# A change to a kernel

A Trainium2 kernel in Tile. Each change is traced through the code before it is run; then its result is given, and at the end why.

## The inputs

From the reference program:

~~~python
D_MODEL = 2048
BATCH = 1
SEQ = 256
DEPTH = 2
MIX_WIDTH = D_MODEL
DN_HEADS = 8
DN_HEAD_DIM = (MIX_WIDTH // 2) // DN_HEADS
DN_WIDTH = DN_HEADS * DN_HEAD_DIM
CONV_K = 4
CHUNK = 64
AT_HEAD_DIM = 64
AT_Q_HEADS = (MIX_WIDTH - DN_WIDTH) // AT_HEAD_DIM
AT_KV_HEADS = 2
AT_WIDTH = AT_Q_HEADS * AT_HEAD_DIM
AT_KV_WIDTH = AT_KV_HEADS * AT_HEAD_DIM
WINDOW = 128
ROPE_THETA = 10000.0
COL_SIZES = (3 * DN_WIDTH, DN_WIDTH, DN_HEADS, DN_HEADS, AT_WIDTH, AT_KV_WIDTH, AT_KV_WIDTH)
IN_COLS = 3 * DN_WIDTH + DN_WIDTH + 2 * DN_HEADS + AT_WIDTH + 2 * AT_KV_WIDTH
FFN_DIM = ((8 * D_MODEL + 3 * 256 - 1) // (3 * 256)) * 256
N_MOD = 6
EPS = 1e-6
kernel_name = "hybrid_deltanet_swa_sink_adaln_block"
_drawn_inputs = setup_inputs
def setup_inputs(seed: int = 0) -> dict:
    key = jax.random.key(seed)
    ks = jax.random.split(key, 20)
    f32 = jnp.float32
    nrm = lambda k, shp, s: jax.random.normal(k, shp, f32) * s
    return {
        "x": nrm(ks[0], (BATCH, SEQ, D_MODEL), 1.0),
        "c": nrm(ks[1], (BATCH, D_MODEL), 1.0),
        "ln_mix": 1.0 + nrm(ks[2], (DEPTH, D_MODEL), 0.02),
        "ln_ffn": 1.0 + nrm(ks[3], (DEPTH, D_MODEL), 0.02),
        "w_ada": nrm(ks[4], (DEPTH, D_MODEL, N_MOD * D_MODEL), D_MODEL ** -0.5),
        "b_ada": nrm(ks[5], (DEPTH, N_MOD * D_MODEL), 0.02),
        "w_in": nrm(ks[6], (DEPTH, D_MODEL, IN_COLS), D_MODEL ** -0.5),
        "dn_conv_w": nrm(ks[7], (DEPTH, CONV_K, 3 * DN_WIDTH), CONV_K ** -0.5),
        "dn_a_log": jnp.log(jax.random.uniform(ks[8], (DEPTH, DN_HEADS), f32, 1.0, 16.0)),
        "dn_dt_bias": jnp.log(jnp.expm1(jax.random.uniform(ks[9], (DEPTH, DN_HEADS), f32, 0.001, 0.1))),
        "dn_norm_w": 1.0 + nrm(ks[10], (DEPTH, DN_HEAD_DIM), 0.02),
        "attn_sinks": nrm(ks[11], (DEPTH, AT_Q_HEADS), 0.5),
        "w_out": nrm(ks[12], (DEPTH, MIX_WIDTH, D_MODEL), MIX_WIDTH ** -0.5),
        "w_gate_up": nrm(ks[13], (DEPTH, D_MODEL, 2 * FFN_DIM), D_MODEL ** -0.5),
        "w_down": nrm(ks[14], (DEPTH, FFN_DIM, D_MODEL), FFN_DIM ** -0.5),
        "ln_final": 1.0 + nrm(ks[15], (D_MODEL,), 0.02),
    }
def setup_inputs(seed=0):
    import zlib
    import numpy as np
    out = dict(_drawn_inputs(seed))
    spreads = {}
    factors = {'ln_mix': 3.748,
     'ln_ffn': 3.098,
     'dn_norm_w': 6.136,
     'attn_sinks': 42.515,
     'ln_final': 7.824}
    for name, (base, spread) in spreads.items():
        noise = np.random.default_rng([zlib.crc32(name.encode()), seed]).standard_normal(out[name].shape)
        drawn = base * np.exp(spread * noise) if base else spread * noise
        out[name] = __import__('jax').numpy.asarray(drawn.astype(out[name].dtype))
    for name, factor in factors.items():
        out[name] = (out[name] * factor).astype(out[name].dtype)
    return out
~~~

## The kernel

This version passes the check below. Parts that the changes do not touch are left out, as marked.

~~~python
import numpy as np
import concourse.bass as bass
import concourse.tile as tile
from concourse import mybir
F32 = mybir.dt.float32
F32R = mybir.dt.float32r
AF = mybir.ActivationFunctionType
ALU = mybir.AluOpType
PSUM = bass.MemoryType.PSUM
D, T, L, H, NH, FT = 2048, 256, 2, 8, 16, 44
KT = D // 128
NF, NB = 22, 2
EPS = 1e-6
NACT, NMID = 30, 8
NEG = -1e30
AHEAD, BATCH = 2, 4
JOBS = [("ak", 0), ("av", 0)] + [("aq", h) for h in range(AHEAD)]
for _h in range(BATCH):
    JOBS += [("k", _h), ("q", _h)] + [("aq", AHEAD + _h // 2)] * (_h % 2)
for _h in range(H):
    JOBS += [("v", _h), ("z", _h)]
    for _n in range(BATCH, H):
        if _n - BATCH == _h:
            JOBS += [("k", _n), ("q", _n), ("aq", _n)]
EARLY = [(kind, h) for kind, h in JOBS if kind in ("ak", "av", "aq", "k", "q") or (kind == "v" and h < 2)]
TILES = EARLY + [job for job in JOBS if job not in EARLY]
GROUPS = ((0, 2), (2, 4), (4, 6), (6, 10), (10, 16))
FIRST = 10
COLS = (1, 0, 2, 4)
ROWS = [(0, m) for m in (2, 4, 3, 5) if m not in COLS] + [(1, m) for m in (1, 0, 2, 4, 3, 5)]
class Cols:
    def __init__(self):
        self.n, self.at = 0, {}
    def add(self, name, n):
        self.at[name] = (self.n, n)
        self.n += n
CONST = Cols()
for _n, _w in (
    ("ident", 128), ("triX", 256), ("sel", 8), ("ls", 128), ("amask", 256), ("cos", 256), ("sin", 256),
    ("own", 128), ("id16", 16), ("bm", 8), ("m16", 8),
):
    CONST.add(_n, _w)
PAR = Cols()
PAR.add("ln_final", 16)
for _l in range(L):
    for _n, _w in (("ln_mix", 16), ("ln_ffn", 16), ("conv", 96), ("norm_w", 1), ("sink", 16), ("a_log", 8), ("dt", 8)):
        PAR.add(f"{_n}{_l}", _w)
def constants():
    p = np.arange(128)[:, None]
    j = np.arange(128)[None, :]
    out = {"sel": p % 32 == np.arange(8)[None, :], "ident": p == j, "triX": np.concatenate([j >= p, np.ones((128, 128))], 1), "ls": p > j}
    own = np.where(j <= p, 0.0, NEG)
    out["amask"] = np.concatenate([np.where(j > p, 0.0, NEG), own], 1)
    inv = 10000.0 ** (-np.arange(32, dtype=np.float32) * np.float32(2.0) / np.float32(64))
    ang = np.arange(T, dtype=np.float32)[None, :] * inv.astype(np.float32)[np.arange(128) % 32][:, None]
    out["cos"] = np.cos(ang.astype(np.float64))
    out["sin"] = np.sin(ang.astype(np.float64)) * np.where(p % 64 < 32, -1.0, 1.0)
    b16 = p // 16 == np.arange(128)[None, :] // 16
    out["own"], out["bm"] = -1.0 * (b16 & (p < j)), b16[:, ::16]
    out["id16"] = p % 16 == np.arange(16)[None, :]
    n = np.arange(8)[None, :] % 4
    out["m16"] = -1.0 * ((p // 32 == n) & (p // 16 % 2 == 1))
    return np.concatenate([np.asarray(out[k], np.float32) for k in CONST.at], 1)
P_, D_, A_, G_, N_ = "tensor", "vector", "scalar", "gpsimd", None
class Timed:
    PRICE = {"vector": (95, 1.07), "scalar": (125, 0.83), "gpsimd": (120, 2.3)}
    def __init__(self, nc):
        self.nc, self.floor, self.end, self.count = nc, 0, 0, 0
        self.form = None
        self.clock = {e: 0 for e in ("tensor", "vector", "scalar", "gpsimd")}
        for e in self.clock:
            setattr(self, e, Engine(self, e))
        self.loads = 0
    def dma(self, out, in_, after=0):
        n = 4
        for d in out.shape:
            n *= d
        self.loads = max(self.loads, self.clock["tensor"], after) + n / 350
        self.nc.sync.dma_start(out=out, in_=in_)
        return self.loads + 2000
    def carry(self, out, in_):
        self.nc.sync.dma_start(out=out, in_=in_)
        self.count += 1
        self.end = max(self.end, self.floor)
    def price(self, e, op, a, k):
# ... lines 86 to 100 left out
        t = first + rest * n
        for name in ("scalar", "scalar1", "scalar2", "bias", "scale"):
            if not isinstance(k.get(name, 0.0), (int, float, type(None))):
                t += 65
# ... lines 105 to 109 left out
    def charge(self, e, op, a, k):
        t = max(self.clock[e], self.floor) + self.price(e, op, a, k)
        self.clock[e] = t
        self.end = max(self.end, t)
        self.count += 1
class Engine:
    def __init__(self, timed, name):
        self.timed, self.name, self.real = timed, name, getattr(timed.nc, name)
    def __getattr__(self, op):
        f = getattr(self.real, op)
        def call(*a, **k):
            self.timed.charge(self.name, op, a, k)
            return f(*a, **k)
        return call
class Held:
    def __init__(self, ap, drop):
        self.ap, self.drop = ap, drop
JOIN = 4, 2
HEADS = {"pm": 3, "psm": 5}, {"w3": 5, "B": 6, "z": 3, "dn": 2, "ry": 2}
FFN = {"pr": 2, "psm": 4}, {"mid": NMID}
START = HEADS[0], {"ry": 1, "wx": 8}
STAGE_TOO = {"ak", "vT", "U", "W", "V", "dy", "av", "junk", "yn", "qi", "ui", "uc", "mc", "hi", "y16", "wy"}
class Build:
    def __init__(self, nc, sb, tc):
        self.nc, self.sb, self.tc = nc, sb, tc
        self.k = self.stage = 0
        self.st = self.ps = None
        self.tiles = self.banks = {}
        self.free = {"act": NACT, "cv": 4, "do": 2, "th": 2, "kq": 3, "n2": 6}
        self.free["head"] = 2
        self.total = dict(self.free)
    def lay(self, stage):
        banks, tiles = stage or ({}, {})
        same = banks is self.banks
        for tag in list(self.tiles) + list(self.banks) * (not same):
            assert self.free.pop(tag) == self.total.pop(tag), tag
        for pool in (self.st, self.ps)[: 1 if same else 2]:
            if pool is not None:
                pool.__exit__(None, None, None)
        self.tiles, self.mine = tiles, set(tiles) | STAGE_TOO
        self.free.update(tiles)
        self.total.update(tiles)
        if stage:
            self.st = self.tc.tile_pool(name=f"st{self.stage}", bufs=1)
            self.stp = self.st.__enter__()
        if not same:
            self.banks = banks
            self.free.update(banks)
            self.total.update(banks)
            if stage:
                self.ps = self.tc.tile_pool(name=f"ps{self.stage}", bufs=1, space=PSUM)
                self.pool = self.ps.__enter__()
        self.stage += 1
    def take(self, tag, phase, n=1):
        while self.free[tag] < n:
            yield N_
        self.free[tag] -= n
        yield phase
    def give(self, tag, n=1):
        self.free[tag] += n
        assert self.free[tag] <= self.total[tag], tag
    def t(self, tag, shape, dt=F32, bufs=None):
        self.k += 1
        pool = self.stp if tag in self.mine else self.sb
        return pool.tile(shape, dt, tag=tag, name=f"{tag}_{self.k}", bufs=self.total.get(tag, bufs))
    def bank(self, tag="psm"):
        self.k += 1
        n = 1024 if tag == "pr" else 512
        return self.pool.tile([128, n], F32, tag=tag, name=f"{tag}_{self.k}", bufs=self.total[tag])
class Steps:
    HOP, SLACK = 300, 600
    def __init__(self, nc):
        self.nc, self.live, self.pump, self.idle = nc, [], lambda: None, lambda: None
    def add(self, gen, rank=1, phase=N_):
        self.live.append([gen, phase, self.now() + self.HOP, rank])
    def start(self, gen, rank):
        nc = self.nc
        nc.floor, nc.end = self.now(), 0
        phase = next(gen)
        self.live.append([gen, phase, nc.end + self.HOP, rank])
        nc.floor = 0
    def now(self):
        return self.nc.clock["tensor"]
    def room(self, engine, slack=SLACK):
        return self.nc.clock[engine] <= self.now() + slack
# ... lines 195 to 210 left out
    def tick(self):
        self.run((P_, N_))
        self.pump()
        self.run((D_, A_, G_, N_))
        self.idle()
    def wait(self):
        n = self.nc.count
        self.tick()
        if self.nc.count == n:
            self.nc.clock["tensor"] += 100
            self.stuck += 1
            assert self.stuck < 10000
        else:
            self.stuck = 0
    stuck = 0
    def grab(self, b, tag):
        while not b.free[tag]:
            self.wait()
        b.free[tag] -= 1
    def drain(self):
        while self.live:
            self.wait()
class Weights:
    AHEAD, SPLIT, BUFS = 6, 5, 4
    def __init__(self, b):
        self.b, self.nc = b, b.nc
        self.units, self.parts, self.marks = [], [], {}
        self.loaded = self.nsplit = self.p = 0
        self.tiles, self.freed, self.ready, self.cur = {}, {}, {}, []
        self.tags = {}
    def add(self, src, n):
        u = len(self.units)
        self.units.append((src, n))
        self.parts += [(u, lo, min(n, lo + 4)) for lo in range(0, n, 4)]
    def mark(self, name):
        self.marks[name] = len(self.units)
    def tile(self, src):
        for u in range(2):
            self.add(src[:, u * 1024 : u * 1024 + 1024], 8)
    def across(self, src, lo, hi):
        self.add(src[:, :, lo * 128 : hi * 128].rearrange("i p c -> p i c"), src.shape[0] * (hi - lo))
    def quad(self, pairs):
        for lo in range(0, KT, 4):
            for src in pairs:
                self.across(src, lo, lo + 4)
    def unit(self):
        return self.parts[min(self.p, len(self.parts) - 1)][0]
    def tag(self, u):
        return "wy" if u < self.marks["mix0"] and u % 2 else "w"
    def room(self):
        u = self.loaded
        return sum(self.tag(v) == self.tag(u) for v in self.tiles) < self.BUFS
    def load(self, upto):
        while self.loaded < min(upto, len(self.units)) and self.room():
            u = self.loaded
            src, n = self.units[u]
            tag = self.tag(u)
            before = self.tags.setdefault(tag, [])
            before.append(u)
            w = self.b.t(tag, [128, 1024], bufs=self.BUFS)
            to = w[:, : n * 128]
            if len(src.shape) == 3:
                to = to.rearrange("p (i c) -> p i c", i=src.shape[1])
            freed = self.freed.get(before[-1 - self.BUFS], 0) if len(before) > self.BUFS else 0
            self.tiles[u] = (w, self.nc.dma(to, src, freed))
            self.loaded += 1
    def split(self, upto, force=True):
        nc, b = self.nc, self.b
        while self.nsplit < min(upto, len(self.parts)):
# ... lines 280 to 306 left out
    def here(self):
        u = self.unit()
        return (
            self.cur or self.p in self.ready or (u < self.loaded and self.tiles[u][1] <= self.nc.clock["tensor"])
        )
    def part(self):
        self.split(self.p + 1)
        self.p += 1
        return self.ready.pop(self.p - 1)
    def block(self):
        if not self.cur:
            self.cur = self.part()
        return self.cur.pop(0)
def trunk(tc, xT, bada, c, c_col, par, con, w_in, w_ba, w_ada0, w_ada, w_out, w_gu, w_dn, out):
    nc = Timed(tc.nc)
    with (
        tc.tile_pool(name="sb", bufs=1) as sb,
        tc.manual_schedule(),
    ):
        b = Build(nc, sb, tc)
        b.lay(START)
        S = Steps(nc)
        pr = b.t("par", [128, PAR.n])
        cn = b.t("con", [128, CONST.n])
        x = b.t("x", [128, KT, T])
        cs = b.t("cs", [128, D])
        cc = b.t("cc", [128, KT])
        mod = b.t("mod", [128, L, 96])
        def wide(a):
            return CONST.at[a][0]
        nc.dma(cc, c_col)
        nc.gpsimd.memset(cs[:, 0 : KT * 32 + 32], 0.0)
        nc.dma(mod, bada)
        nc.dma(pr, par)
        nc.dma(cn[:, : wide("ls")], con[:, : wide("ls")])
        x_at = [nc.dma(x[:, lo : lo + 4, :], xT[:, lo : lo + 4, :]) for lo in range(0, KT, 4)]
        def P(name, lo=0, hi=None):
            a, n = PAR.at[name]
            return pr[:, a + lo : a + (n if hi is None else hi)]
        def C(name):
            a, n = CONST.at[name]
            return cn[:, a : a + n]
        ident, triX, ls = C("ident"), C("triX"), C("ls")
        tri, ones = triX[:, 0:128], triX[:, 128:256]
        one = ones[:, 0:1]
        half_c = b.t("halfc", [128, 2, 2])
        nc.vector.memset(half_c[:, 0, :], 0.5)
        nc.vector.memset(half_c[:, 1, :], -0.5)
        W = Weights(b)
        for l in range(L):
            if l == 0:
                for lo, hi in GROUPS[:-1]:
                    n = 8 // (hi - lo)
                    for i in range(0, len(EARLY), n):
                        W.across(w_in[0, i : i + n], lo, hi)
            W.mark(f"mix{l}")
            if l > 0:
                W.quad([w_in[l, 0:2], w_in[l, 2:4]])
            for job in JOBS[4:] if l else JOBS:
# ... lines 366 to 368 left out
                else:
                    W.tile(src)
# ... lines 371 to 375 left out
            for nb in range(NB):
                for f in range(2 if nb == 0 else 0, NF):
                    for g in range(2):
                        W.tile(w_gu[l, nb * NF + f, g])
# ... lines 380 to 385 left out
        class Ada:
            BUFS = 3
            def __init__(self):
                self.todo = [(0, m, j, i) for j in range(8) for m in (1, 0) for i in range(4)]
                self.first = len(self.todo)
                self.todo += [(0, m, j, i) for m in COLS[2:] for j in range(8) for i in range(4)]
                self.cols = len(self.todo)
                self.todo += [(l, m, k, i) for l, m in ROWS for k in range(KT) for i in range(2)]
                self.last = {it[:2]: n + 1 for n, it in enumerate(self.todo)}
                self.nload = self.nstart = self.ndone = self.force = 0
                self.tiles, self.sums, self.freed, self.have = {}, {}, {}, set()
                self.busy, self.groups, self.ready = [False, False], 0, False
                self.due = [(64, W.marks["mix0"])] + [
                    (n, W.marks[at] - 6)
                    for n, at in (
                        (135, "out0"), (162, "ffn0"), (192, "down0"), (345, "mix1"), (345, "out1"), (352, "ffn1"), (384, "down1")
                    )
                ]
                self.quiet = [W.marks[at] for at in ("ffn0", "mix1", "ffn1", "end")]
            def want(self, u):
                lo_n, lo_u = self.due[0]
                for n, uu in self.due[1:]:
                    if u < uu:
                        return lo_n + int((n - lo_n) * max(0, u - lo_u) / (uu - lo_u) + 0.999)
                    lo_n, lo_u = n, uu
                return lo_n
            def room(self):
                n = self.nload - self.ndone
                return n < (b.total["wx"] if self.nload < self.first else self.BUFS)
            def load(self):
                l, m, k, i = self.todo[self.nload]
                early = self.nload < self.first
                w = b.t("wx" if early else "wada", [128, 1024], bufs=self.BUFS)
                n = self.nload - (b.total["wx"] if early else self.BUFS)
                if self.nload < self.cols:
                    src = w_ada0[COLS.index(m), k, i]
                else:
                    src = w_ada[ROWS.index((l, m)), k][:, i * 1024 : i * 1024 + 1024]
                self.tiles[self.nload] = (w, nc.dma(w, src, self.freed.get(n, 0)))
                self.nload += 1
# ... lines 426 to 473 left out
            def finish(self, m, j, size, to, half):
# ... lines 475 to 492 left out
                self.have.update((0, m, k) for k in range(2 * j, 2 * (j + size)))
            def rows(self, n):
                l, m, k, i = self.todo[n]
                w, _ = self.tiles.pop(n)
# ... lines 497 to 518 left out
            def through(self, l, m):
                self.force = self.last[l, m]
                while not all((l, m, k) in self.have for k in range(KT)):
                    S.wait()
            def loads(self, u):
                n = min(max(self.want(u + 3), self.force), len(self.todo))
                while self.nload < n and self.room():
                    self.load()
            def step(self):
                u = W.unit()
                hush = any(at - 3 <= u <= at for at in self.quiet)
                while self.ready and self.nstart < self.nload and self.tiles[self.nstart][1] <= S.now():
# ... lines 531 to 537 left out
                    self.nstart += 1
                    S.start(self.rows(n), 1)
        ada = Ada()
        first, na, nw = [], 0, 0
        for n, upto in zip([0] + [len(EARLY) * (hi - lo) // 8 for lo, hi in GROUPS[:-1]], [hi for _, hi in GROUPS]):
            m = upto * 4 - na
            both = [((i + 1) / m, 0, na + i + 1) for i in range(m)] + [((i + 0.5) / n, 1, nw + i + 1) for i in range(n)]
            first += [e[1:] for e in sorted(both)]
            na, nw = na + m, nw + n
        first.insert(40, (2, 0))
        w_of = {}
        def load_ba(l):
            b.free["kq"] -= 1
            w_of[l] = b.t("kq", [128, KT, 32])
            nc.dma(w_of[l], w_ba[l])
        def pump():
            while first:
                kind, n = first[0]
                if kind == 0 and ada.room():
                    ada.load()
                elif kind == 1 and W.room():
                    W.load(n)
                elif kind == 2 and b.free["kq"]:
                    load_ba(0)
                    nc.dma(cn[:, wide("ls") :], con[:, wide("ls") :])
                else:
                    break
                first.pop(0)
            u = W.unit()
            if not first:
                W.load(u + W.AHEAD + 1)
                ada.loads(u)
            W.split(W.p + W.SPLIT, force=False)
        def M(l, m, lo=0, hi=16):
            return mod[:, l, m * 16 + lo : m * 16 + hi]
        def mm3(q, w, a, first, last):
            wh, wl, nc.floor = w
            nc.tensor.matmul(q, wh, a[:, 0, :], start=first, stop=False)
            nc.tensor.matmul(q, wh, a[:, 1, :], start=False, stop=False)
            nc.tensor.matmul(q, wl, a[:, 0, :], start=False, stop=last)
            nc.floor = 0
        def mm2(q, w, a, first, last):
            wh, wl, nc.floor = w
            nc.tensor.matmul(q, wh, a.rearrange("p a c -> p (a c)"), start=first, stop=False)
            nc.tensor.matmul(q[:, 0:T], wl, a[:, 0, :], start=False, stop=last)
            nc.floor = 0
        def into(q, mm, acts, lo, hi):
            for k in range(lo, hi):
                S.tick()
                while acts[k] is None or not W.here():
                    S.wait()
                mm(q, W.block(), acts[k], k == lo, k == hi - 1)
        def gemm(acts, lo=0, hi=None, tag="pm"):
            S.grab(b, tag)
            q = b.bank(tag)[:, 0:T]
            into(q, mm3, acts, lo, len(acts) if hi is None else hi)
            return Held(q, lambda: b.give(tag))
        def gemm_two(acts, lo=0, hi=None, tag="pm"):
            S.grab(b, tag)
            q = b.bank(tag)
            into(q, mm2, acts, lo, len(acts) if hi is None else hi)
            return Held(q, lambda: b.give(tag))
        def gemm_pair(acts):
            S.grab(b, "pr")
            q = b.bank("pr")
            for i in range(2):
                into(q[:, i * 512 : i * 512 + 512], mm2, acts, 0, KT)
            return Held(q, lambda: b.give("pr"))
        def quad(mm, qs, make):
            for k, a in enumerate(make()):
                if k % 4 == 0:
                    ws = [W.part() for _ in range(4)]
                for i in range(4):
                    mm(qs[i], ws[i][k % 4], a, k == 0, k == KT - 1)
                W.load(W.unit() + W.AHEAD + 1)
                W.split(W.p + 1 + k % 4)
        def gemm_quad(make):
            tags = ("pm", "pm", "psm", "psm")
            for tag in tags:
                S.grab(b, tag)
            qs = [Held(b.bank(tag)[:, 0:T], lambda tag=tag: b.give(tag)) for tag in tags]
            quad(mm3, [q.ap for q in qs], make)
            return qs
        def pair_quad(make):
            for _ in range(2):
                S.grab(b, "pr")
            qs = [Held(b.bank("pr"), lambda: b.give("pr")) for _ in range(2)]
            quad(mm2, [q.ap[:, i * 512 : i * 512 + 512] for q in qs for i in range(2)], make)
            return qs
        def act_tile(tag="act"):
            return b.t(tag, [128, 2, T], F32R)
        def split_act(src, outs, at, tag="act"):
            yield from b.take(tag, A_)
            a = act_tile(tag)
            nc.scalar.copy(out=a[:, 0, :], in_=src)
            yield D_
            nc.vector.tensor_tensor(out=a[:, 1, :], in0=src, in1=a[:, 0, :].bitcast(F32), op=ALU.subtract)
            outs[at] = a
        def power(out, in_, which):
            nc.gpsimd.tensor_tensor(out=out, in0=in_, in1=half_c[:, which, :], op=ALU.pow)
# ... lines 638 to 657 left out
        def rms(key):
            S.grab(b, "psm")
            q = b.bank()
            for tb in range(2):
                for i, s in enumerate(sums[key]):
                    nc.tensor.matmul(
                        q[:, tb : tb + 1], s[:, tb * 128 : (tb + 1) * 128], one, start=i == 0, stop=i == 1
                    )
            b.give("th")
            b.give("psm")
            return rms_row([q[:, 0:2]])
# ... lines 669 to 696 left out
                def scaled(k):
                    y = b.t("cv", [128, T])
                    nc.vector.scalar_tensor_tensor(
                        out=y, in0=x[:, k, :], scalar=g[:, k : k + 1], in1=rb.ap, op0=ALU.mult, op1=ALU.mult
                    )
                    ys.append(y)
# ... lines 703 to 781 left out
        def partial(i):
            if i // 2 not in slots:
                assert b.free["act"]
                b.free["act"] -= 1
                slots[i // 2] = [b.t("act", [128, 2, T]), 2]
            return slots[i // 2][0][:, i % 2, :]
        def drop_partial(i):
            slots[i // 2][1] -= 1
            if not slots[i // 2][1]:
                del slots[i // 2]
                b.give("act")
        def keep(q, i, begin):
            to = partial(i)
            eng = D_ if not begin or nc.clock["vector"] < nc.clock["scalar"] else A_
            yield eng
            if not begin:
                nc.vector.tensor_tensor(out=to, in0=q.ap, in1=to, op=ALU.add)
            elif eng == A_:
                nc.scalar.copy(out=to, in_=q.ap)
            else:
                nc.vector.tensor_copy(out=to, in_=q.ap)
            q.drop()
        def added(q, i, then):
            to = partial(i)
            yield D_
            nc.vector.tensor_tensor(out=to, in0=q.ap, in1=to, op=ALU.add)
            q.drop()
            yield from then(Held(to, lambda: drop_partial(i)))
        def betas(l, hs, got):
# ... lines 811 to 839 left out
            beta = b.t("beta", [128, 2, 8], bufs=2)
            nc.scalar.activation(out=beta, in_=ba[:, :, 0:8], func=AF.Tanh, scale=0.5)
            na = b.t("nega", [128, 8], bufs=1)
            nc.scalar.activation(out=na, in_=P(f"a_log{l}"), func=AF.Exp)
            v, u, s, s2, y = (b.t(n, [128, 2, 8], bufs=1) for n in ("sp_v", "sp_u", "sp_s", "sp_s2", "sp_y"))
            yield D_
# ... lines 846 to 848 left out
            yield A_
            nc.scalar.activation(out=u, in_=u, func=AF.Exp, scale=-1.0)
            yield D_
            nc.vector.tensor_scalar(out=beta, in0=beta, scalar1=0.5, scalar2=0.5, op0=ALU.mult, op1=ALU.add)
            nc.vector.tensor_scalar(out=na, in0=na, scalar1=-1.0, scalar2=None, op0=ALU.mult)
            yield D_
            nc.vector.tensor_scalar(out=s, in0=u, scalar1=2.0, scalar2=None, op0=ALU.add)
            nc.vector.reciprocal(out=s, in_=s)
            nc.vector.tensor_tensor(out=s, in0=s, in1=u, op=ALU.mult)
            nc.vector.tensor_tensor(out=s2, in0=s, in1=s, op=ALU.mult)
            nc.vector.tensor_scalar(out=y, in0=s2, scalar1=2.0 / 15, scalar2=2.0 / 13, op0=ALU.mult, op1=ALU.add)
            for n in (11, 9, 7, 5, 3, 1):
                nc.vector.tensor_tensor(out=y, in0=y, in1=s2, op=ALU.mult)
                nc.vector.tensor_scalar(out=y, in0=y, scalar1=2.0 / n, scalar2=None, op0=ALU.add)
                if n in (9, 5):
                    yield D_
            nc.vector.tensor_tensor(out=y, in0=y, in1=s, op=ALU.mult)
            g = b.t("g", [128, 2, 8], bufs=2)
            nc.vector.scalar_tensor_tensor(out=g, in0=v, scalar=0.0, in1=y, op0=ALU.max, op1=ALU.add)
            for tb in range(2):
                nc.vector.tensor_tensor(out=g[:, tb, :], in0=g[:, tb, :], in1=na, op=ALU.mult)
            got += [beta, g]
        def rope(q, res):
            yield from b.take("cv", N_)
            yield from b.take("ry", A_)
            xs = b.t("cv", [128, T])
            y = b.t("ry", [128, T])
            for i in range(4):
                nc.scalar.copy(out=xs[i * 32 : i * 32 + 32, :], in_=q.ap[(i ^ 1) * 32 : (i ^ 1) * 32 + 32, :])
                if i == 1:
                    yield A_
            yield D_
            nc.vector.tensor_tensor(out=y, in0=q.ap, in1=C("cos"), op=ALU.mult)
            q.drop()
            yield G_
            nc.gpsimd.tensor_tensor(out=xs, in0=xs, in1=C("sin"), op=ALU.mult)
            yield D_
            nc.vector.tensor_tensor(out=y, in0=y, in1=xs, op=ALU.add)
            b.give("cv")
            res.append(y)
        def kv_heads(l, kvq, got):
            while len(kvq) < 2:
                yield N_
            qk, qv = kvq
            yield from b.take("cv", A_)
            vT = b.t("cv", [128, T])
            nc.scalar.copy(out=vT, in_=qv.ap)
            qv.drop()
            res = []
            yield from rope(qk, res)
            k = res[0]
            yield from b.take("psm", P_)
            v = b.t("av", [128, 2, 128], bufs=1)
            q = b.bank()
            for tb in range(2):
                nc.tensor.transpose(q[:, tb * 128 : tb * 128 + 128], vT[:, tb * 128 : tb * 128 + 128], ident)
            b.give("cv")
            yield A_
            kks = []
            for n in range(2):
                kk = b.t("ak", [128, T], bufs=2)
                for hh in range(2):
                    nc.scalar.copy(out=kk[hh * 64 : hh * 64 + 64, :], in_=k[n * 64 : n * 64 + 64, :])
                kks.append(kk)
            b.give("ry")
            yield D_
            nc.vector.tensor_copy(out=v.rearrange("p a c -> p (a c)"), in_=q[:, 0:256])
            b.give("psm")
            ns = b.t("nsink", [128, 16], bufs=2)
            nc.vector.tensor_scalar(out=ns, in0=P(f"sink{l}"), scalar1=-1.0, scalar2=None, op0=ALU.mult)
            got += kks + [v, ns]
        SPANS = ((0, 0, 128), (1, 128, 384))
        def attention(l, j, q, kv, outs):
            while len(kv) < 4:
                yield N_
            res = []
            yield from rope(q, res)
            while j and outs[j - 1] is None:
                yield N_
            yield from b.take("psm", P_, 2)
            q = res[0]
            kk, v, ns = kv[j // 4], kv[2], kv[3]
            vh = v[:, :, (j // 4) * 64 : (j // 4) * 64 + 64]
            ss, sms = [b.bank() for _ in range(2)], []
            for lo, hi, k0, k1 in ((0, 128, 0, 128), (128, 384, 0, 256)):
                for hh in range(2):
                    at = slice(hh * 64, hh * 64 + 64)
                    c0 = min(lo, 128)
                    nc.tensor.matmul(ss[hh][:, lo:hi], q[at, c0 : c0 + 128], kk[at, k0:k1], start=True, stop=True)
            b.give("ry")
            for hh in range(2):
                yield from b.take("w3", D_)
                h, s = 2 * j + hh, ss[hh]
                sm = b.t("w3", [128, 384])
                mx = b.t("amx", [128, 2], bufs=2)
                for tb, lo, hi in SPANS:
                    ma = C("amask")[:, 128:256] if tb == 0 else C("amask")
                    nc.vector.tensor_tensor_reduce(
                        out=sm[:, lo:hi], in0=s[:, lo:hi], in1=ma, scale=1.0, scalar=-3e38,
                        op0=ALU.add, op1=ALU.max, accum_out=mx[:, tb : tb + 1],
                    )
# ... lines 950 to 999 left out
        def twice_silu(out, y):
            yield from b.take("th", A_)
            th = b.t("th", [128, T])
            nc.scalar.activation(out=th, in_=y, func=AF.Tanh, scale=0.5)
            yield D_
            nc.vector.scalar_tensor_tensor(out=out, in0=th, scalar=1.0, in1=y, op0=ALU.add, op1=ALU.mult)
            b.give("th")
        def conv_silu(l, out, q, ct, st, name):
            cw = P(f"conv{l}", ct * 4, ct * 4 + 4)
            yield from b.take("cv", A_)
            y = b.t("cv", [128, T])
            nc.scalar.activation(out=y, in_=q.ap, func=AF.Copy, scale=cw[:, 3:4])
            for d in (1, 2, 3):
                yield D_
# ... lines 1014 to 1018 left out
            yield from twice_silu(out, y)
            b.give("cv")
            st[name] = out
        def gate(q, st):
            yield from b.take("z", N_)
            z = b.t("z", [128, T])
            yield from twice_silu(z, q.ap)
            q.drop()
            st["z"] = z
        def pairs(ap, s):
            return ap.rearrange("p (m two b) -> p m two b", two=2, b=s)
        def scores(l, h, st, bt):
            while len(st["bg"]) < 2:
                yield N_
            beta, g = st["bg"]
            yield from b.take("w3", G_)
            gt = b.t("w3", [128, 384])
            nc.gpsimd.tensor_tensor(out=gt[:, 0:256], in0=triX, in1=g[:, 0, h : h + 1].to_broadcast([128, 256]), op=ALU.mult)
            nc.gpsimd.tensor_tensor(out=gt[:, 256:384], in0=tri, in1=g[:, 1, h : h + 1].to_broadcast([128, 128]), op=ALU.mult)
            yield from b.take("psm", P_)
            qe = b.bank()
            nc.tensor.matmul(qe[:, 0:256], ls, gt[:, 0:256], start=True, stop=False)
            nc.tensor.matmul(qe[:, 128:256], ones, gt[:, 256:384], start=False, stop=True)
            nc.tensor.matmul(qe[:, 256:384], ls, gt[:, 256:384], start=True, stop=True)
            b.give("w3")
            yield from b.take("w3", A_)
            E = b.t("w3", [128, 384])
            nc.scalar.activation(out=E, in_=qe[:, 0:384], func=AF.Exp)
            b.give("psm")
            yield G_
            ed = E.rearrange("p (a c) -> p a c", c=128)
            for i in (0, 2):
                nc.gpsimd.affine_select(
                    out=ed[:, i, :], in_=ed[:, i, :], pattern=[[1, 128]], compare_op=ALU.is_ge, fill=0.0,
                    base=0, channel_multiplier=-1,
                )
            while "q" not in st or "k" not in st:
                yield N_
            yield from b.take("B", N_)
            yield from b.take("cv", A_)
            kq = st["kq"]
            sq = b.t("cv", [128, T])
            nc.scalar.activation(out=sq, in_=kq[:, 1, :], func=AF.Square)
            yield from b.take("psm", P_, 2)
            g1, g2 = b.bank(), b.bank()
            kqf = kq.rearrange("p a c -> p (a c)")
            nc.tensor.matmul(g1, kq[:, 0, 0:128], kqf, start=True, stop=True)
            nc.tensor.matmul(g2[:, 0:256], kq[:, 0, 128:256], kq[:, :, 128:256], start=True, stop=True)
            for tb in range(2):
                nc.tensor.matmul(g2[:, 256 + tb : 257 + tb], sq[:, tb * 128 : tb * 128 + 128], one, start=True, stop=True)
            b.give("kq")
            b.give("cv")
            yield D_
            sk = b.t("sk", [128, 2], bufs=2)
            junk = b.t("junk", [128, 128], bufs=2)
            for tb, src in ((0, g1[:, 0:128]), (1, g2[:, 0:128])):
                nc.vector.tensor_tensor_reduce(
                    out=junk, in0=src, in1=ident, scale=1.0, scalar=4 * EPS, op0=ALU.mult, op1=ALU.add,
                    accum_out=sk[:, tb : tb + 1],
                )
            sc = b.t("sc", [128, 2], bufs=2)
            nc.vector.reciprocal(out=sc, in_=sk)
            nc.vector.tensor_tensor(out=sc, in0=sc, in1=beta[:, :, h], op=ALU.mult)
            B = b.t("B", [128, 2, 384])
            nc.vector.scalar_tensor_tensor(
# ... lines 1084 to 1113 left out
            if bt["n"] == BATCH:
                S.add(inverses(bt, bt["ui"]), 0)
        def inverses(bt, ui):
            yield A_
            qi = b.t("qi", [64, 272], bufs=1)
# ... lines 1119 to 1125 left out
            nc.vector.tensor_copy(out=ui[:, 1:256:34], in_=qi[:, 1:256:34])
            def parts(of, n):
                t = 8 // n
                v = of.rearrange("p (t r) -> p t r", t=t)[:, :, 0 : 2 * n * 16].rearrange("p t (i c) -> p t i c", c=16)
                return lambda i, j: v[:, :, i * n : i * n + n, j * n : j * n + n]
# ... lines 1131 to 1166 left out
        def delta(l, h, st, bt, y16, outs):
# ... lines 1168 to 1171 left out
            MT = B[:, 0, :]
            MT3 = MT.rearrange("p (a c) -> p a c", a=3)
            U = b.t("U", [128, 256], bufs=2)
# ... lines 1175 to 1275 left out
            V = b.t("V", [128, 2, 128], bufs=2)
# ... lines 1277 to 1301 left out
            I = B[:, 1, :]
# ... lines 1303 to 1343 left out
        def swiglu(q, mids, f):
# ... lines 1345 to 1352 left out
            sg = b.t("th", [128, T])
            nc.scalar.activation(out=sg, in_=gu[:, 0, :], func=AF.Silu)
            yield D_
            md = gu[:, 1, :]
# ... lines 1357 to 1365 left out
        th = b.t("th", [128, KT])
        nc.scalar.activation(out=th, in_=cc, func=AF.Tanh, scale=0.5)
        nc.vector.tensor_scalar(out=th, in0=th, scalar1=0.5, scalar2=0.5, op0=ALU.mult, op1=ALU.add)
        nc.vector.tensor_tensor(out=cs[:, 31 : KT * 32 : 32], in0=th, in1=cc, op=ALU.mult)
        S.pump, S.idle = pump, ada.step
        hs = [None] * KT
        S.grab(b, "psm")
        S.add(ada.products(), 0)
        S.add(first_normed(x_at, P("ln_mix0"), hs), 0)
        for g, (lo, hi) in enumerate(GROUPS[:-1]):
            for i in range(len(EARLY)):
                S.add(keep(gemm(hs, lo, hi, "pm" if i % 8 < 3 else "psm"), i, g == 0))
        while None in hs or ada.ndone < ada.first or first:
            S.wait()
        b.lay(HEADS)
        for l in range(L):
            kvq, kv, bgs = [], [], []
            four = {}
            if l > 0:
                load_ba(l)
                hs, make = normed(f"m{l}", P(f"ln_mix{l}"), l, 0, 1)
                four = dict(zip(JOBS, gemm_quad(make)))
            def project(kind, h, then, rank=1):
                if (kind, h) in four:
                    S.add(then(four[kind, h]), rank)
                elif l == 0 and (kind, h) in EARLY:
                    i = TILES.index((kind, h))
                    S.add(added(gemm(hs, *GROUPS[-1]), i, then), rank)
                else:
                    S.add(then(gemm(hs)), rank)
            def put(q):
                kvq.append(q)
                yield from ()
            outs = [None] * KT
            y16s = [b.t("y16", [128, 256], bufs=2) for _ in range(2)]
            for y16 in y16s:
                nc.gpsimd.memset(y16, 0.0)
            ui = b.t("ui", [64, 272], bufs=1)
            nc.gpsimd.memset(ui, 0.0)
            nc.gpsimd.memset(ui[:, 0:256:17], 1.0)
            sts, bts = {}, [{"ui": ui} for _ in range(H // BATCH)]
            for kind, h in JOBS:
                if kind in ("ak", "av"):
# ... lines 1409 to 1468 left out
def kernel(**inputs):
# ... lines 1470 to 1473 left out
    def col(v):
        return v.reshape(-1, 128).T
    def row(v):
        return np.broadcast_to(v[None, :], (128, v.size))
# ... lines 1478 to 1514 left out
    args = [nc.dram_tensor(n, v.shape, mybir.dt.from_np(v.dtype), kind="ExternalInput").ap() for n, v in ins.items()]
    args.append(nc.dram_tensor("out", (128, KT, T), F32, kind="ExternalOutput").ap())
# ... lines 1517 to 1522 left out
~~~

## The check

Each version is built for the chip and then run in the instruction-level simulator with its race detector on. The run must end, and the outputs must be finite and agree with the reference within bounds. A version can fail by a data race, a semaphore race, a deadlock, NaN or inf, wrong values, a read of memory that it has not written, or a refusal by the build. The simulator fills memory that was never written with NaN and refuses most reads of bytes that still belong to an earlier tile. Tile gives a tile its slot at its first write; tiles of one tag take their slots in the order in which the code first writes them, while other ready work may be reordered; a deadlock over slots is found when the kernel is built.

## Change 1, to the kernel above

~~~diff
--- before.py
+++ after.py
@@ -36,8 +36,8 @@
         self.n += n
 CONST = Cols()
 for _n, _w in (
-    ("ident", 128), ("triX", 256), ("sel", 8), ("ls", 128), ("amask", 256), ("cos", 256), ("sin", 256),
-    ("own", 128), ("id16", 16), ("bm", 8), ("m16", 8),
+    ("ident", 128), ("triX", 256), ("sel", 8), ("amask", 256), ("cos", 256), ("sin", 256),
+    ("own", 128), ("id16", 16), ("bm", 8), ("m16", 8), ("rows", 6), ("of", 8),
 ):
     CONST.add(_n, _w)
 PAR = Cols()
@@ -48,7 +48,7 @@
 def constants():
     p = np.arange(128)[:, None]
     j = np.arange(128)[None, :]
-    out = {"sel": p % 32 == np.arange(8)[None, :], "ident": p == j, "triX": np.concatenate([j >= p, np.ones((128, 128))], 1), "ls": p > j}
+    out = {"sel": p % 32 == np.arange(8)[None, :], "ident": p == j, "triX": np.concatenate([j >= p, np.ones((128, 128))], 1)}
     own = np.where(j <= p, 0.0, NEG)
     out["amask"] = np.concatenate([np.where(j > p, 0.0, NEG), own], 1)
     inv = 10000.0 ** (-np.arange(32, dtype=np.float32) * np.float32(2.0) / np.float32(64))
@@ -60,6 +60,9 @@
     out["id16"] = p % 16 == np.arange(16)[None, :]
     n = np.arange(8)[None, :] % 4
     out["m16"] = -1.0 * ((p // 32 == n) & (p // 16 % 2 == 1))
+    r = [p % 4 == i for i in range(4)]
+    out["rows"] = np.concatenate([r[0], r[2], r[1] | r[3], -1.0 * r[1], -1.0 * r[3], r[0] | r[2]], 1)
+    out["of"] = p // 4 == np.arange(8)[None, :]
     return np.concatenate([np.asarray(out[k], np.float32) for k in CONST.at], 1)
 P_, D_, A_, G_, N_ = "tensor", "vector", "scalar", "gpsimd", None
 class Timed:
@@ -125,10 +128,10 @@
     def __init__(self, ap, drop):
         self.ap, self.drop = ap, drop
 JOIN = 4, 2
-HEADS = {"pm": 3, "psm": 5}, {"w3": 5, "B": 6, "z": 3, "dn": 2, "ry": 2}
+HEADS = {"pm": 3, "psm": 5}, {"w3": 4, "B": 5, "z": 3, "dn": 2, "ry": 2}
 FFN = {"pr": 2, "psm": 4}, {"mid": NMID}
 START = HEADS[0], {"ry": 1, "wx": 8}
-STAGE_TOO = {"ak", "vT", "U", "W", "V", "dy", "av", "junk", "yn", "qi", "ui", "uc", "mc", "hi", "y16", "wy"}
+STAGE_TOO = {"ak", "vT", "U", "W", "V", "dy", "av", "junk", "yn", "qi", "ui", "uc", "mc", "hi", "y16", "wy", "up", "down", "dh", "g4"}
 class Build:
     def __init__(self, nc, sb, tc):
         self.nc, self.sb, self.tc = nc, sb, tc
@@ -338,7 +341,7 @@
         nc.gpsimd.memset(cs[:, 0 : KT * 32 + 32], 0.0)
         nc.dma(mod, bada)
         nc.dma(pr, par)
-        nc.dma(cn[:, : wide("ls")], con[:, : wide("ls")])
+        nc.dma(cn[:, : wide("amask")], con[:, : wide("amask")])
         x_at = [nc.dma(x[:, lo : lo + 4, :], xT[:, lo : lo + 4, :]) for lo in range(0, KT, 4)]
         def P(name, lo=0, hi=None):
             a, n = PAR.at[name]
@@ -346,7 +349,7 @@
         def C(name):
             a, n = CONST.at[name]
             return cn[:, a : a + n]
-        ident, triX, ls = C("ident"), C("triX"), C("ls")
+        ident, triX = C("ident"), C("triX")
         tri, ones = triX[:, 0:128], triX[:, 128:256]
         one = ones[:, 0:1]
         half_c = b.t("halfc", [128, 2, 2])
@@ -559,7 +562,7 @@
                     W.load(n)
                 elif kind == 2 and b.free["kq"]:
                     load_ba(0)
-                    nc.dma(cn[:, wide("ls") :], con[:, wide("ls") :])
+                    nc.dma(cn[:, wide("amask") :], con[:, wide("amask") :])
                 else:
                     break
                 first.pop(0)
@@ -865,9 +868,42 @@
             nc.vector.tensor_tensor(out=y, in0=y, in1=s, op=ALU.mult)
             g = b.t("g", [128, 2, 8], bufs=2)
             nc.vector.scalar_tensor_tensor(out=g, in0=v, scalar=0.0, in1=y, op0=ALU.max, op1=ALU.add)
+            g4 = b.t("g4", [128, 2, 8, 4], bufs=1)
             for tb in range(2):
-                nc.vector.tensor_tensor(out=g[:, tb, :], in0=g[:, tb, :], in1=na, op=ALU.mult)
-            got += [beta, g]
+                nc.vector.tensor_tensor(
+                    out=g4[:, tb], in0=g[:, tb, :].unsqueeze(2).to_broadcast([128, 8, 4]),
+                    in1=na.unsqueeze(2).to_broadcast([128, 8, 4]), op=ALU.mult,
+                )
+            yield from b.take("psm", P_)
+            q = b.bank()[0:32, 0:384]
+            g0, g1 = (g4[:, tb].rearrange("p h j -> p (h j)") for tb in range(2))
+            nc.tensor.matmul(q[:, 0:256], g0, triX, start=True, stop=False)
+            nc.tensor.matmul(q[:, 128:256], g1, tri, start=False, stop=True)
+            nc.tensor.matmul(q[:, 256:384], g1, tri, start=True, stop=True)
+            yield from b.take("w3", A_)
+            yield from b.take("w3", A_)
+            hi, lo = (b.t("w3", [128, 384])[0:32, :] for _ in range(2))
+            hr = hi.bitcast(F32R)
+            nc.scalar.copy(out=hr, in_=q)
+            yield D_
+            nc.vector.tensor_tensor(out=lo, in0=q, in1=hi, op=ALU.subtract)
+            b.give("psm")
+            up, down = b.t("up", [32, 384], F32R, bufs=1), b.t("down", [32, 2, 128], bufs=1)
+            m = C("rows")[0:32, :]
+            ends = [t.rearrange("p (a c) -> p a c", a=3)[:, 0:3:2, :] for t in (hi, lo)]
+            nc.vector.tensor_scalar(
+                out=down, in0=ends[1], scalar1=m[:, 4:5], scalar2=m[:, 5:6], op0=ALU.mult, op1=ALU.add
+            )
+            nc.vector.scalar_tensor_tensor(
+                out=down, in0=ends[0], scalar=m[:, 3:4], in1=down, op0=ALU.mult, op1=ALU.add
+            )
+            yield D_
+            nc.vector.tensor_scalar(
+                out=lo, in0=lo, scalar1=m[:, 1:2], scalar2=m[:, 2:3], op0=ALU.mult, op1=ALU.add
+            )
+            nc.vector.scalar_tensor_tensor(out=up, in0=hi, scalar=m[:, 0:1], in1=lo, op0=ALU.mult, op1=ALU.add)
+            b.give("w3", 2)
+            got += [beta, up, down]
         def rope(q, res):
             yield from b.take("cv", N_)
             yield from b.take("ry", A_)
@@ -1028,19 +1064,16 @@
         def pairs(ap, s):
             return ap.rearrange("p (m two b) -> p m two b", two=2, b=s)
         def scores(l, h, st, bt):
-            while len(st["bg"]) < 2:
+            while len(st["bg"]) < 3:
                 yield N_
-            beta, g = st["bg"]
-            yield from b.take("w3", G_)
-            gt = b.t("w3", [128, 384])
-            nc.gpsimd.tensor_tensor(out=gt[:, 0:256], in0=triX, in1=g[:, 0, h : h + 1].to_broadcast([128, 256]), op=ALU.mult)
-            nc.gpsimd.tensor_tensor(out=gt[:, 256:384], in0=tri, in1=g[:, 1, h : h + 1].to_broadcast([128, 128]), op=ALU.mult)
+            beta, up, down = st["bg"]
+            yield A_
+            dh = b.t("dh", [32, 2, 128], F32R, bufs=2)
+            nc.scalar.activation(out=dh, in_=down, func=AF.Copy, scale=C("of")[0:32, h : h + 1])
             yield from b.take("psm", P_)
             qe = b.bank()
-            nc.tensor.matmul(qe[:, 0:256], ls, gt[:, 0:256], start=True, stop=False)
-            nc.tensor.matmul(qe[:, 128:256], ones, gt[:, 256:384], start=False, stop=True)
-            nc.tensor.matmul(qe[:, 256:384], ls, gt[:, 256:384], start=True, stop=True)
-            b.give("w3")
+            nc.tensor.matmul(qe[:, 0:256], dh[:, 0, :], up[:, 0:256], start=True, stop=True)
+            nc.tensor.matmul(qe[:, 256:384], dh[:, 1, :], up[:, 256:384], start=True, stop=True)
             yield from b.take("w3", A_)
             E = b.t("w3", [128, 384])
             nc.scalar.activation(out=E, in_=qe[:, 0:384], func=AF.Exp)
~~~

### Trace

1. Hunks in order.
   - CONST loses `ls` (128 columns) and gains `rows` (6) and `of` (8); `constants()` builds them.
   - HEADS: `w3` goes 5 to 4, `B` goes 6 to 5. STAGE_TOO gains `up`, `down`, `dh`, `g4`.
   - The two constant DMAs now split at `wide("amask")`, and the `ls` name goes.
   - `betas` writes g·na to `g4` [128,2,8,4], takes one `psm` bank and two `w3` slots, and builds `up` [32,384] F32R and `down` [32,2,128]. `got` now has 3 entries.
   - `scores` builds `dh` [32,2,128] F32R and runs two K=32 matmuls into `qe` in place of `gt` and three matmuls.

2. Are the constants loaded under their names? The order is ident, triX, sel, amask and onward. The first DMA covers columns 0 to 391, and the second covers amask to the end, so `rows` and `of` are in the second. It is issued from the `first` list, and `while None in hs or ada.ndone < ada.first or first` empties that list before `b.lay(HEADS)`. The readers use `w3`, a HEADS tag, so they come after it. In the printed code `ls` is read only by the removed matmuls; part of the file is left out.

3. Space per partition. Removed: one w3 of 1536 bytes, one B of 3072, and ls of 512, in all 5120. Added: rows and of 56, g4 256, up 1536, down 1024, dh 2·1024 = 2048, in all 4920. The HEADS stage shrinks by 200 bytes before padding. Other stages gain no new tile, since the new tags are allocated only from `stp` when used.

4. Does the cumulative matmul give the right sums? `g0` is lhsT [128,32] with row index 4h+j, and triX is [128,256]. Out[:,0:128] is c0[c], the sum over p ≤ c of g0. Out[:,128:256] is the total of g0, and the second matmul (`start=False`) adds c1[c]. The third has `start=True`. It clears bits of the whole bank in quadrant 0, but both sums in 0:256 are already finished, and per the Trainium skill's PSUM page only bits are cleared, not data. TensorE writes land in issue order. Out[:,256:384] is c1 alone. Shapes are 32 partitions and 384 columns, inside one bank.

5. Are the factors right? `up` on j=0..3: j0: hi·1 + lo·0 + 0; j1: 1; j2: lo; j3: 1. `down`: the first instruction gives lo·(−r3) + (r0|r2), then adds hi·(−r1): j0: 1, j1: −hi, j2: 1, j3: −lo. The product summed over j is hi[c] − hi[i] + lo[c] − lo[i] = cum[c] − cum[i]. `ends` takes thirds 0 and 2 through `0:3:2`, shape [32,2,128], matching `down`. `down` reads `lo` before `lo` is overwritten in place, and `up` reads `lo` afterwards. For head h=0, `of` keeps rows 0 to 3; h=3 keeps 12 to 15; h=7 keeps 28 to 31. The middle block uses `dh[:,0,:]` with total0 + c1[c], which matches the old expression.

6. Operand legality. VectorE reads one PSUM tensor (`in0=q`) with `hi` in SBUF. ScalarE reads PSUM and writes SBUF. Scalars are [32,1] columns of `cn`, all starting at partition 0. F32R matmul operands `dh` and `up` are written as F32R by ScalarE and VectorE. GpSimd no longer builds `gt`, and its affine_select stays on SBUF.

7. Slots. `betas` holds psm (1 of 5) and takes w3 twice; scores wait on `len(st["bg"]) < 3`, so they hold no w3 before betas ends. Later, scores can hold E while waiting on `B`. Four heads of a batch take 4 of 5 B, and the next head takes the fifth, with `kq` 3 limiting pairs. The release points of B and the rest of attention are left out. Nothing printed closes a cycle of holders, so a deadlock stays possible but unshown. `up` and `down` have one buffer each; the layer's readers all sit in the HEADS stage before the next `lay`.

8. Are the values fed to Exp the same everywhere? In the old code `ls[p,i] = p > i` and `tri[p,c] = p <= c`. For c < i no p qualifies, so qe was 0 and exp gave 1. In the new code the same entry is cum[c] − cum[i], which is minus the sum of g over c < p ≤ i. With g = −exp(a_log)·softplus(...), that is positive.

9. How large does it get? exp(a_log) is uniform on 1 to 16, mean about 8.5. `ln_mix` is scaled by 3.748; with the modulation h has rms near 4.4, and w_in has scale D^-0.5, so the dt projection has spread near 4.4. dt_bias is about −3. Softplus of a value with mean −3 and spread 4.4 averages about 0.7. So g averages near −6 a token. For i=127, c=0 the argument is about 127·6 ≈ 750; for i=16, c=0 it is already near 95. fp32 exp overflows above about 88.7.

10. Does anything limit it? The printed line is `nc.scalar.activation(out=E, in_=qe[:, 0:384], func=AF.Exp)`, straight from PSUM with no min or mask. So E holds +inf in the lower parts of blocks 0 and 2. The affine_select for `i in (0, 2)` comes after and replaces j < p with 0.0, by selection, not by product. The middle block's argument is total0 − c0[i] + c1[c] ≤ 0, so it is safe. The final outputs would therefore be clean, but inf does stand in E as written by ScalarE and read by GpSimd.

11. Precision of the kept half. cum reaches a thousand or more. hi plus an F32R-rounded lo, and fp32 sums, leave an error around 1e-4 in the exponent, which is small. At c = i the terms cancel.

12. Weighing. The algebra, space and flags close. The fault met on every schedule is the overflow of Exp for masked entries in layer 0. It ends the run if non-finite intermediate values count against the version; if only the outputs count, the select hides it. The slot cut is a lesser risk. The forecast is inf on the way.

Verdict before the run: it produces NaN or inf (chance of passing: 38 in 100).

### Result

The version produced NaN or inf.

~~~text
NonfiniteError: dt.float32@psm_590_2676_set:[[512, 128], [1, 384]]_acted has 11988 nonfinite elements, 24.3896484375%
~~~

## Trying a fix

Steps 9 and 10 found it. `psm_590_2676_set` with [1, 384] on 128 partitions fits bank `qe`, and `_acted` its Exp. The 11988 elements fit within 2·8128 masked entries. The repair must bound the argument before Exp; `min` with 0 leaves kept entries alone but for rounding.

~~~diff
--- before.py
+++ after.py
@@ -1075,8 +1075,10 @@
             nc.tensor.matmul(qe[:, 0:256], dh[:, 0, :], up[:, 0:256], start=True, stop=True)
             nc.tensor.matmul(qe[:, 256:384], dh[:, 1, :], up[:, 256:384], start=True, stop=True)
-            yield from b.take("w3", A_)
+            yield from b.take("w3", D_)
             E = b.t("w3", [128, 384])
-            nc.scalar.activation(out=E, in_=qe[:, 0:384], func=AF.Exp)
-            b.give("psm")
+            nc.vector.tensor_scalar(out=E, in0=qe[:, 0:384], scalar1=0.0, scalar2=None, op0=ALU.min)
+            b.give("psm")
+            yield A_
+            nc.scalar.activation(out=E, in_=E, func=AF.Exp)
             yield G_
             ed = E.rearrange("p (a c) -> p a c", c=128)
~~~

With the argument at most 0, Exp yields at most 1, and the select then writes the same zeros as before. `E` is the same `w3` tile, so no space or slot is added, and the bank is given back after VectorE's read. The remaining risks are the precision of exponents formed from differences of large cumulative sums, and slot order on the shifted schedule. Both weigh little, since the build already went through with these slot counts. Chance of passing: 83 in 100.

The patched version passed the check.

The run confirms that bounding the argument before Exp ends the nonfinite report, and that the slot cuts and precision pass with it; neither was tested alone, and the patched version was not run on a chip. The patch removes the inf that the check reports. The select writes 0.0 over those entries with or without it, so by the code it quiets the check and mends no output. It gives up Exp's direct read of PSUM for one more VectorE pass, which blocks 0 and 2 alone need. "Both weigh little, since the build already went through" is too strong: that build shows the slots for its own order only, not for the shifted one, and nothing of precision.

## Why change 1 failed

The deciding rule is that NaN or inf in an activation's result fails even on the way; it comes from the check and the message.

In the kernel before the change, `ls` and `tri` protected the same Exp line: for c < i no p satisfies both p > i and p <= c, so the argument was 0.

On a chip (not run) the printed select with `fill=0.0` replaces those entries before use, so by the code only the checker objects.

The trace in hindsight. The forecast was right. Steps 8 to 10 decided it, and they hold. Recounted: 5120 bytes removed, 4920 added; 16·6 = 96 is above 88.7. Pairs at least 15 apart in two blocks number 113·114 = 12882, near the reported 11988, so the estimated mean gate in step 9 was fair for the reported bank. Step 4 slips in one word: 4h+j is the column index of `g0`, and so the row index of the output; its sums are not touched by this. Step 7 rested on left-out release points, and step 11's 1e-4 was a guess. The patched version keeps `w3` 4 and `B` 5 and the same hi/lo factors and passes, which settles both doubts for that version, the slots at its build and the precision only to within the bounds of the check.

To carry over. When a decay exp(cum[c] − cum[i]) replaces a masked sum, check the sign and size of the entries that a later select discards, because this check counts an inf on the way.
